# A change to a kernel

A Trainium2 kernel in Tile for eight cores. Each change is traced through the code before it is run; then its result is given, and at the end why.

## The inputs

From the reference program:

~~~python
D_MODEL = 1024
BATCH = 1
SEQ = 512
DEPTH = 2
CHUNK = 64
N_MIXERS = 2
RWKV_HEAD = 64
RWKV_HEADS = D_MODEL // RWKV_HEAD
DECAY_LORA = 64
AAA_LORA = 64
MV_LORA = 32
GATE_LORA = 160
GN_EPS = 64e-5
CONV_WIDTH = 31
FFN_CONV_WIDTH = 3
D_FF = 2816
MEM_TOKENS = 256
XATTN_HEADS = 4
XATTN_HEAD_DIM = D_MODEL // XATTN_HEADS
NORM_EPS = 1e-6
LN_EPS = 1e-5
kernel_name = 'hybrid_rwkv7_conformer_memxattn_trunk'
~~~

The reference program's inputs, by name, type and shape, before any split over the cores:

~~~text
x: bfloat16 [1, 512, 1024]
mem: bfloat16 [1, 256, 1024]
mem_norm_g: bfloat16 [1024]
norm_mix_g: bfloat16 [2, 1024]
norm_xattn_g: bfloat16 [2, 1024]
norm_ffn_g: bfloat16 [2, 1024]
final_norm_g: bfloat16 [1024]
rwkv_mu: bfloat16 [1, 6, 1024]
rwkv_w_r: bfloat16 [1, 1024, 1024]
rwkv_w_k: bfloat16 [1, 1024, 1024]
rwkv_w_v: bfloat16 [1, 1024, 1024]
rwkv_w_o: bfloat16 [1, 1024, 1024]
rwkv_w0: bfloat16 [1, 1024]
rwkv_w1: bfloat16 [1, 1024, 64]
rwkv_w2: bfloat16 [1, 64, 1024]
rwkv_a0: bfloat16 [1, 1024]
rwkv_a1: bfloat16 [1, 1024, 64]
rwkv_a2: bfloat16 [1, 64, 1024]
rwkv_g1: bfloat16 [1, 1024, 160]
rwkv_g2: bfloat16 [1, 160, 1024]
rwkv_k_k: bfloat16 [1, 1024]
rwkv_k_a: bfloat16 [1, 1024]
rwkv_r_k: bfloat16 [1, 16, 64]
rwkv_ln_g: bfloat16 [1, 1024]
rwkv_ln_b: bfloat16 [1, 1024]
rwkv_v0: bfloat16 [0, 1024]
rwkv_v1: bfloat16 [0, 1024, 32]
rwkv_v2: bfloat16 [0, 32, 1024]
conv_w_in: bfloat16 [1, 1024, 2048]
conv_b_in: bfloat16 [1, 2048]
conv_dw: bfloat16 [1, 31, 1024]
conv_dw_b: bfloat16 [1, 1024]
conv_ln_g: bfloat16 [1, 1024]
conv_ln_b: bfloat16 [1, 1024]
conv_w_out: bfloat16 [1, 1024, 1024]
conv_b_out: bfloat16 [1, 1024]
xattn_w_q: bfloat16 [2, 1024, 1024]
xattn_w_kv: bfloat16 [2, 1024, 2048]
xattn_w_o: bfloat16 [2, 1024, 1024]
ffn_w_in: bfloat16 [2, 1024, 5632]
ffn_dw: bfloat16 [2, 3, 5632]
ffn_w_out: bfloat16 [2, 2816, 1024]
~~~

## The kernel

This version passes the check below. Parts that the changes do not touch are left out, as marked.

~~~python
from contextlib import ExitStack
import numpy as np
import ml_dtypes
import concourse.bass as bass
from concourse import mybir
F32 = mybir.dt.float32
BF = mybir.dt.bfloat16
HF = mybir.dt.float16
FR = mybir.dt.float32r
A = mybir.AluOpType
AF = mybir.ActivationFunctionType
AX = mybir.AxisListType
C8 = ("core_a", "core_b", "hbm")
C4 = ("core_a", "core_b")
G8 = [list(range(8))]
EC = float(np.exp(-0.5))
def _dbg(*a):
    pass
def input_shard_spec():
    return {
        "mem": (None, "hbm", None),
        "rwkv_w_r": (None, None, C8),
# ... lines 23 to 41 left out
    ident = np.eye(128)
# ... lines 43 to 59 left out
def kernel(tc, ins, outs):
    nc = tc.nc
    out = outs[0]
    V, S, P, T = nc.vector, nc.scalar, nc.gpsimd, nc.tensor
# ... lines 64 to 66 left out
    ET = mybir.EngineType
    ms_ctx = tc.manual_schedule(engines={ET.Activation, ET.SP, ET.PE, ET.DVE, ET.Pool})
    ctab = nc.inline_tensor(_const_table(), name="ctab")
    NCT = 128 * 5 + 512 + 768 + 128 + 64
    with (
        tc.tile_pool(name="cst", bufs=1) as cp,
        tc.tile_pool(name="big", bufs=3) as bigp,
        tc.tile_pool(name="wrk", bufs=1) as wp,
# ... lines 75 to 78 left out
    ):
        S.preload_act_table_set("natural_log_exp_and_others")
        def dep(inst, prev):
            tc.add_manual_dep(inst.ins, prev.ins.name,
                              mybir.DependencyInfo(mybir.DependencyClass.Sync, mybir.DependencyReason.DATA), reason="gate")
        kp_ = st_l.enter_context(tc.tile_pool(name="wkv", bufs=1))
        ap_ = st_r.enter_context(tc.tile_pool(name="pha", bufs=1, side="right"))
        def ps(nm):
            return pp.tile([128, 512], F32, tag="b", name=nm)
        def psb(nm, dt=HF):
            return pp.tile([128, 1024], dt, tag="b", name=nm)
        def ag(dst, src, pat, kw="repeat"):
            with tc.collective(replica_groups=G8, shared_outs=[dst], sems=1) as cc:
                (recv,) = cc.sems
                inc = cc.remote_dma_broadcast_einops(dst, src, remote_sem=recv, **{kw: pat})
                cc.wait_inc(recv, inc, acquire=[dst])
        def bc(ap, n):
            return ap.unsqueeze(len(ap.shape)).broadcast_to(list(ap.shape) + [n])
        sd = nc.sync.dma_start
        xt = ap_.tile([128, 4, 1024], BF, name="xt")
        xsrc = ins["x"][0].rearrange("(b p) d -> b p d", p=128)
        sd(out=xt[:, 0], in_=xsrc[0])
        CT = cp.tile([128, NCT], BF, name="CT")
# ... lines 102 to 104 left out
        ident = CT[:, 0:128]
        BO = CT[:, 128:256]
        CENT = CT[:, 256:384]
        BOM = CT[:, 384:512]
        ONESD = CT[:, 512:640]
        MA = CT[:, 640:1152]
        LV = [CT[:, 1152 + 128 * l:1152 + 128 * (l + 1)] for l in range(6)]
        LV0T = CT[:, 1920:2048]
        I64 = CT[:, 2048:2112]
        gv = cp.tile([128, 2, 13, 4], BF, name="gv")
# ... lines 115 to 118 left out
        wk0 = ap_.tile([128, 2, 4, 128], BF, name="wk0")
        wr0 = ap_.tile([128, 2, 4, 128], BF, name="wr0")
        wv0 = ap_.tile([128, 2, 4, 128], BF, name="wv0")
        w1w = ap_.tile([128, 2, 4, 64], BF, name="w1w")
        w1a = ap_.tile([128, 2, 4, 64], BF, name="w1a")
        w1g = ap_.tile([128, 2, 4, 160], BF, name="w1g")
        def ldw(t, n):
            sd(out=t[:].rearrange("p a j c -> p a (j c)"), in_=ins[n][0].rearrange("(a p j) c -> p a (j c)", a=2, p=128))
        rows = ap_.tile([48, 128], BF, name="rows")
        V.memset(rows[:], 0.0)
        wag2 = ap_.tile([128, 3, 128], BF, name="wag2")
# ... lines 130 to 148 left out
        def load_xw(l, pool):
            wq = pool.tile([128, 8, 256], BF, tag="wq", name="wq")
            wk = pool.tile([128, 8, 256], BF, tag="wk", name="wk")
            wv = pool.tile([128, 8, 256], BF, tag="wv", name="wv")
            wo = pool.tile([128, 2, 1024], BF, name="wo")
            h256 = (pid // 2) * 256
            def ld_q():
                for a in range(2):
                    yield sd(out=wq[:, a * 4:a * 4 + 4], in_=ins["xattn_w_q"][l, a * 512:a * 512 + 512].rearrange("(p j) e -> p j e", p=128))
            def ld_kv(t, o_):
                for a in range(2):
                    yield sd(out=t[:, a * 4:a * 4 + 4],
                             in_=ins["xattn_w_kv"][l][a * 512:a * 512 + 512, bass.ds(h256 + o_, 256)].rearrange("(p j) e -> p j e", p=128))
            def ld_o():
                yield sd(out=wo[:], in_=ins["xattn_w_o"][l].rearrange("(c p) d -> p c d", p=128))
            return (wq, wk, wv, wo), (ld_q, lambda: ld_kv(wk, 0), lambda: ld_kv(wv, 1024), ld_o)
        def run_ld(fns, gate=None):
            for fn in fns:
                for d_ in fn():
                    if gate is not None:
                        dep(d_, gate)
        def load_win(l, gate=None):
            win = rp.tile([128, 8, 2, 352], BF, tag="win", name="win")
            for a in range(2):
                for g in range(2):
                    d_ = sd(out=win[:, a * 4:a * 4 + 4, g, :],
                            in_=ins["ffn_w_in"][l][a * 512:a * 512 + 512, bass.ds(pid * 352 + g * 2816, 352)].rearrange("(p j) c -> p j c", p=128))
                    if gate is not None:
                        dep(d_, gate)
            return win
        def load_wout(l, mbs, gate=None):
            ts = []
            src = ins["ffn_w_out"][l].rearrange("(r q) d -> q r d", r=8)
            for mb in mbs:
                n = min(128, 352 - mb * 128)
                t = rp.tile([128, 8, 1024], BF, tag=f"wout{mb}", name=f"wout{mb}")
                for q in range(4):
                    d_ = sd(out=t[0:n, 2 * q:2 * q + 2], in_=src[mb * 128:mb * 128 + n, 2 * q:2 * q + 2])
                    if gate is not None:
                        dep(d_, gate)
                ts.append(t)
            return ts
        wrm = cp.tile([128, 512], BF, name="wrm")
        V.memset(wrm[:], 0.0)
        def warm(n, cols=512):
            pw_ = ps("warm")
            for _ in range(n):
                T.matmul(pw_[:, 0:cols], wrm[:, 0:128], wrm[:, 0:cols], start=True, stop=True)
        warm(10)
        eps6 = cp.tile([128, 1], F32, name="eps6")
        V.memset(eps6[:], 1e-6)
        epsgn = cp.tile([128, 1], F32, name="epsgn")
        V.memset(epsgn[:], 64e-5)
        eps5 = cp.tile([128, 1], F32, name="eps5")
        V.memset(eps5[:], 1e-5)
        b10 = cp.tile([128, 1], F32, name="b10")
        V.memset(b10[:], float(10.0 * np.log(2.0)))
        mhalf = cp.tile([128, 4], F32, name="mhalf")
        V.memset(mhalf[:], -0.5)
        one1 = cp.tile([1, 64], BF, name="one1")
        V.memset(one1[:], 1.0)
        hT = ap_.tile([128, 8, 513], HF, name="hT")
        V.memset(hT[:, :, 0:1], 0.0)
        lpay = ap_.tile([128, 3, 64], HF, name="lpay")
        V.memset(lpay[:, 2, :], 0.0)
        scm = kp_.tile([128, 8, 64], BF, name="scm")
        V.memset(scm[:], 1.0)
        V.memset(scm[:, :, 0:1], 0.0)
        PP = kp_.tile([128, 8, 65], F32, name="PP")
        V.memset(PP[:, :, 0:1], 1.0)
        MB = kp_.tile([128, 8, 128], HF, name="MB")
        V.memset(MB[:, 0:2, :], 0.0)
        BZt = kp_.tile([128, 4, 2, 2, 64], HF, name="BZt")
        KZt = kp_.tile([128, 4, 2, 2, 64], HF, name="KZt")
        GT = kp_.tile([128, 8, 2, 64], HF, name="GT")
        HH = kp_.tile([128, 8, 2, 64], F32, name="HH")
        for t in (BZt, KZt, GT, HH):
            P.memset(t[:], 0.0)
        idh = cp.tile([128, 128], HF, name="idh")
        idf = cp.tile([128, 128], F32, name="idf")
        PM = cp.tile([128, 2, 64], F32, name="PM")
        ssA = wp.tile([128, 4], F32, name="ssA")
        rsA = wp.tile([128, 4], F32, name="rsA")
        junk = wp.tile([128, 1024], BF, name="junk")
        junk2 = ap_.tile([128, 1024], BF, tag="t2k", name="junk2")
        def sq_act(b):
            S.activation(junk[:], xt[:, b], AF.Square, accum_out=ssA[:, b:b + 1])
        def sq_dve(b):
            V.scalar_tensor_tensor(junk2[:], xt[:, b], 1.0, xt[:, b], A.mult, A.mult, accum_out=ssA[:, b:b + 1])
        def rsq(b):
            S.activation(rsA[:, b:b + 1], ssA[:, b:b + 1], AF.Ln, bias=eps6[:], scale=1.0 / 1024.0)
            S.activation(rsA[:, b:b + 1], rsA[:, b:b + 1], AF.Exp, scale=-0.5)
        def scl(b):
            V.tensor_scalar(xt[:, b].bitcast(HF), xt[:, b], rsA[:, b:b + 1], None, A.mult)
        def tpo(b):
            hb = xt[:, b].bitcast(HF).rearrange("p (a f j) -> p a f j", a=2, j=4)
            tp = psb(f"tpA{b}")
            for a in range(2):
                for j in range(4):
                    kc = a * 4 + j
                    T.transpose(tp[:, kc * 128:kc * 128 + 128], hb[:, a, :, j], idh[:])
            return tp
        def evA(b, tp, cpy):
            cpy(hT[:, :, 1 + b * 128:1 + b * 128 + 128], tp[:].rearrange("p (k t) -> p k t", k=8))
# ... lines 253 to 275 left out
        gf = cp.tile([128, 2, 13, 4], F32, name="gf")
        gmu = ap_.tile([128, 2, 6, 4], F32, name="gmu")
        gm1 = ap_.tile([128, 2, 6, 4], F32, name="gm1")
# ... lines 279 to 284 left out
        for nm, t, mi_ in (("k", wk0, 2), ("r", wr0, 0), ("v", wv0, 3)):
            prv = ap_.tile([128, 8, 128], HF, name=f"wp_{nm}")
# ... lines 287 to 294 left out
        xw0, xl0 = load_xw(0, ap_)
# ... lines 296 to 300 left out
        memt = xt[:, 0]
        gmem = xt[:, 1]
        def proj(nm, mid=None):
            p_ = ps(f"pj_{nm}")
            cur, prv = wsc[nm]
            for kc in range(8):
                T.matmul(p_[:], prv[:, kc, :], hT[:, kc, 0:512], start=kc == 0, stop=False)
            for kc in range(8):
                if kc == 5 and mid:
                    mid()
                T.matmul(p_[:], cur[:, kc, :], hT[:, kc, 1:513], start=False, stop=kc == 7)
            return p_
        own = ap_.tile([128, 8, 65], HF, name="own")
        V.tensor_copy(own[:], hT[:, :, bass.ds(pid * 64, 65)])
        xx = ap_.tile([128, 8, 64], HF, name="xx")
        V.tensor_tensor(xx[:], own[:, :, 0:64], own[:, :, 1:65], A.subtract)
        og = ap_.tile([128, 8, 64], HF, name="og")
# ... lines 318 to 320 left out
        for nm, i in (("w", 1), ("a", 4), ("g", 5)):
            m = ap_.tile([128, 8, 64], HF, name=f"mx_{nm}")
# ... lines 323 to 329 left out
        pv = cp.tile([128, 48], F32, name="pv")
        V.tensor_copy(pv[:], pv_ps[:, 0:48])
        w0h = cp.tile([128, 4], F32, name="w0h")
# ... lines 333 to 335 left out
        ka1 = cp.tile([128, 1], F32, name="ka1")
# ... lines 337 to 339 left out
        for kc in range(8):
            T.matmul(l1a[0:64, 0:64], w1w[:, kc // 4, kc % 4, :], mix["w"][:, kc, :], start=kc == 0, stop=kc == 7)
        for kc in range(8):
            T.matmul(l1a[64:128, 0:64], w1a[:, kc // 4, kc % 4, :], mix["a"][:, kc, :], start=kc == 0, stop=kc == 7)
        for kc in range(8):
            T.matmul(l1g[:, 0:64], w1g[:, kc // 4, kc % 4, 0:128], mix["g"][:, kc, :], start=kc == 0, stop=kc == 7)
        for kc in range(8):
            T.matmul(l1g[0:32, 64:128], w1g[:, kc // 4, kc % 4, 128:160], mix["g"][:, kc, :], start=kc == 0, stop=kc == 7)
        sqk = kp_.tile([128, 512], BF, tag="s1", name="sqk")
        S.activation(sqk[:], pk[:], AF.Square, scale=w0h[:, 2:3])
        kkn = kp_.tile([128, 512], F32, tag="f1", name="kkn")
# ... lines 351 to 353 left out
        tg = ap_.tile([128, 2, 64], F32, name="tg")
# ... lines 355 to 357 left out
        rk_ = kp_.tile([128, 512], F32, tag="f2", name="rk_")
# ... lines 359 to 364 left out
        lall = ap_.tile([128, 8, 3, 64], HF, name="lall")
        ag(lall[:], lpay[:], "R p c f -> S p R c f")
        S.preload_act_table_set("natural_log_exp_and_others")
        S.activation(rk_[:], rk_[:], AF.Ln, scale=float(2.0 ** 20))
        S.activation(rk_[:], rk_[:], AF.Exp, scale=-0.5, bias=b10[:])
        S.preload_act_table_set("exp_and_others")
        k_bf = kp_.tile([128, 512], HF, tag="s4", name="k_bf")
        ssm = wp.tile([128, 2], F32, name="ssm")
        V.scalar_tensor_tensor(junk[:], memt, 1.0, memt, A.mult, A.mult, accum_out=ssm[:, 0:1])
        V.tensor_scalar(ssm[:, 1:2], ssm[:, 0:1], 1.0 / 1024.0, 1e-6, A.mult, A.add)
        P.tensor_tensor(ssm[:, 0:1], ssm[:, 1:2], mhalf[:, 0:1], A.pow)
        an = kp_.tile([128, 512], HF, name="an")
        V.tensor_tensor(an[:], kkn[:], rk_[:], A.mult)
        V.tensor_copy(idf[:], ident)
        V.tensor_tensor(PM[:, 0], ident[:, 0:64], ident[:, 64:128], A.add)
        V.tensor_scalar(PM[:, 1], PM[:, 0], 1.0 / 1024.0, None, A.mult)
        V.tensor_scalar(PM[:, 0], PM[:, 0], 1.0 / 1024.0, None, A.mult)
        BR = cp.tile([128, 128], BF, name="BR")
        V.tensor_scalar(BR[:], BO, pv[:, 7:8], None, A.mult)
        mb_ = ap_.tile([128, 2, 128, 4], HF, tag="t2k", name="mb_")
        V.scalar_tensor_tensor(mb_[:].rearrange("p a f j -> p (a f j)"), memt, ssm[:, 0:1], gmem, A.mult, A.mult)
        zw = ps("zw")
        za = ps("za")
        zg = ps("zg")
        zwi = []
        def zwa():
            zwi.append(T.matmul(zw[:], wag2[0:64, 0, :], lall[0:64, :, 1, :], start=True, stop=True))
            T.matmul(za[:], wag2[64:128, 0, :], lall[64:128, :, 1, :], start=True, stop=True)
        pr = proj("r", zwa)
        r_bf = kp_.tile([128, 512], HF, name="r_bf")
        run_ld(xl0[1:4], zwi[0])
        sd(out=wag2[:, 1, :], in_=ins["rwkv_g2"][0, 0:128])
        sd(out=wag2[0:32, 2, :], in_=ins["rwkv_g2"][0, 128:160])
        for a in range(2):
            sd(out=gv[:, a, 2:4], in_=ins["norm_xattn_g"][:, a * 512:a * 512 + 512].rearrange("l (p j) -> p l j", p=128))
        xown = cp.tile([128, 512], BF, name="xown")
        for a in range(2):
            sd(out=xown[a * 64:a * 64 + 64, :], in_=ins["x"][0][bass.ds(pid * 64, 64), a * 512:a * 512 + 512])
        w_o = bigp.tile([128, 8, 1024], BF, tag="big", name="w_o")
        for q in range(4):
            sd(out=w_o[:, 2 * q:2 * q + 2], in_=ins["rwkv_w_o"][0].rearrange("(r p) d -> p r d", p=128)[:, 2 * q:2 * q + 2])
        gown = cp.tile([128, 4, 512], BF, name="gown")
# ... lines 407 to 409 left out
        fdr = wp.tile([12, 352], BF, name="fdr")
# ... lines 411 to 414 left out
        lgb = cp.tile([128, 2, 8], BF, name="lgb")
# ... lines 416 to 418 left out
        T.matmul(zg[:], wag2[:, 1, :], lall[:, :, 0, :], start=True, stop=False)
        T.matmul(zg[:], wag2[:, 2, :], lall[:, :, 2, :], start=False, stop=True)
        tw = kp_.tile([128, 512], F32, tag="f1", name="tw")
        S.activation(tw[:], zw[:], AF.Tanh, bias=w0h[:, 0:1], scale=0.5)
        ta = kp_.tile([128, 512], HF, tag="s5", name="ta")
# ... lines 424 to 427 left out
        L = kp_.tile([128, 512], F32, tag="f2", name="L")
        V.tensor_tensor_scan(L[:], scm[:].rearrange("p c t -> p (c t)"), tw[:], 0.0, A.mult, A.add)
        c3 = lambda ap: ap.rearrange("p (c t) -> p c t", c=8)
        Pinv = kp_.tile([128, 512], F32, name="Pinv")
        S.activation(Pinv[:], L[:], AF.Exp, scale=-1.0)
        S.activation(PP[:, :, 1:65], c3(L[:]), AF.Exp)
        PC = PP[:, :, 64:65]
        _dbg(nc, "P", PP[:, :, 1:65])
        an_a = kp_.tile([128, 512], HF, tag="s3", name="an_a")
        V.tensor_scalar(an_a[:], ta[:], -0.5, -0.5, A.mult, A.add)
        bvec = kp_.tile([128, 512], HF, tag="s2", name="bvec")
        V.tensor_tensor(bvec[:], an[:], an_a[:], A.mult)
        bt = kp_.tile([128, 512], FR, name="bt")
        kt = kp_.tile([128, 512], FR, name="kt")
        AR = kp_.tile([128, 4, 2, 128], FR, name="AR")
        q4 = lambda ap: ap.rearrange("p (c q) t -> p c q t", c=4)
        arv = lambda i: AR[:, :, i, :].rearrange("p c (q t) -> p c q t", q=2)
        fac = kp_.tile([128, 512], HF, tag="s1", name="fac")
        P.tensor_scalar(fac[:], ta[:], w0h[:, 3:4], ka1[:], A.mult, A.add)
        kp = kp_.tile([128, 512], HF, tag="kp", name="kp")
        V.tensor_tensor(bt[:], bvec[:], Pinv[:], A.mult)
        P.tensor_tensor(kp[:], k_bf[:], fac[:], A.mult)
        P.tensor_tensor(arv(1), q4(c3(r_bf[:])), q4(PP[:, :, 1:65]), A.mult)
        V.tensor_tensor(arv(0), q4(c3(an[:])), q4(PP[:, :, 0:64]), A.mult)
        P.tensor_tensor(kt[:], kp[:], Pinv[:], A.mult)
        v_bf = kp_.tile([128, 512], HF, name="v_bf")
        S.copy(v_bf[:], pvv[:])
        bh = kp_.tile([128, 512], HF, tag="s5", name="bh")
        kh = kp_.tile([128, 512], HF, name="kh")
        rkp = kp_.tile([128, 512], HF, name="rkp")
        dPC = kp_.tile([128, 8, 64], HF, name="dPC")
        g_bf = kp_.tile([128, 512], HF, name="g_bf")
        S.copy(g_bf[:], zg[:])
        gx = cp.tile([128, 2, 2, 4], F32, name="gx")
        P.tensor_scalar(gx[:], gv[:, :, 2:4], 1.0 / 16.0, None, A.mult)
        def xpre_q(l, xw):
            wq = xw[0]
            wqT = wp.tile([128, 2, 8, 128], BF, name="wqT")
            for ec in range(2):
                tq = psb(f"tq{l}{ec}", BF)
                for kc in range(8):
                    T.transpose(tq[:, kc * 128:kc * 128 + 128], wq[:, kc, ec * 128:ec * 128 + 128], ident)
                S.copy(wqT[:, ec].rearrange("p k t -> p (k t)"), tq[:])
            return wqT
        def xpre_kv(l, xw):
            _, wk, wv, _ = xw
            pkv = ps(f"pkv{l}")
            for w_, o_ in ((wk, 0), (wv, 2)):
                for ec in range(2):
                    for kc in range(8):
                        T.matmul(pkv[:, (o_ + ec) * 128:(o_ + ec) * 128 + 128], w_[:, kc, ec * 128:ec * 128 + 128],
                                 memT[:, kc, :], start=kc == 0, stop=kc == 7)
            kvT = wp.tile([128, 4, 128], HF, name="kvT")
            S.copy(kvT[:].rearrange("p c m -> p (c m)"), pkv[:])
            return kvT
        def xpre_a(l, wqT, kvT, parts=(0, 1), Ao=None):
            if Ao is None:
                Ao = wp.tile([128, 8, 128], HF, name="Ao")
            for a in parts:
                pA = ps(f"pA{l}{a}")
                for j in range(4):
                    kc = a * 4 + j
                    for ec in range(2):
                        T.matmul(pA[:, j * 128:j * 128 + 128], wqT[:, ec, kc, :], kvT[:, ec, :], start=ec == 0, stop=ec == 1)
                for j in range(4):
                    S.activation(Ao[:, a * 4 + j], pA[:, j * 128:j * 128 + 128], AF.Copy, scale=gx[:, a, l, j:j + 1])
            return Ao
        def xpre_b(l, xw, kvT):
            wo = xw[3]
            Bo = wp.tile([128, 1024], HF, name="Bo")
            for a in range(2):
                pB = ps(f"pB{l}{a}")
                for ec in range(2):
                    T.matmul(pB[:], kvT[:, 2 + ec, :], wo[:, ec, a * 512:a * 512 + 512], start=ec == 0, stop=ec == 1)
                S.copy(Bo[:, a * 512:a * 512 + 512], pB[:])
            return Bo
        def gather_ab(Ao, Bo):
            Aall = bigp.tile([128, 8, 8, 128], HF, tag="big", name="Aall")
            Ball = bigp.tile([128, 8, 1024], HF, tag="big", name="Ball")
            with tc.collective(replica_groups=G8, shared_outs=[Aall[:], Ball[:]], sems=2) as cc:
                i0 = cc.remote_dma_broadcast_einops(Aall[:].rearrange("p r k m -> p r (k m)"), Ao[:].rearrange("p k m -> p (k m)"),
                                                    remote_sem=cc.sems[0], repeat="R p f -> S p R f")
                i1 = cc.remote_dma_broadcast_einops(Ball[:], Bo[:], remote_sem=cc.sems[1], repeat="R p f -> S p R f")
                cc.wait_inc(cc.sems[0], i0, acquire=[Aall[:]])
                cc.wait_inc(cc.sems[1], i1, acquire=[Ball[:]])
            return Aall, Ball
        AB = kp_.tile([128, 2, 4, 2, 128], HF, name="AB")
        AK = kp_.tile([128, 2, 4, 2, 128], HF, name="AK")
        AZt = kp_.tile([128, 4, 2, 2, 64], HF, name="AZt")
        Vt = kp_.tile([128, 4, 2, 64], HF, name="Vt")
        m4 = MA.rearrange("p (c a t) -> p c a t", c=2, a=2)
        def amat_mm(g, src):
            pb2 = [ps(f"a{g}{h}") for h in range(2)]
            for c in (2 * g, 2 * g + 1):
                for h in range(2):
                    hs = slice(h * 64, h * 64 + 64)
                    T.matmul(pb2[h][:, (c % 2) * 256:(c % 2) * 256 + 256], src[hs, c * 128:c * 128 + 128],
                             AR[hs, c].rearrange("p a t -> p (a t)"), start=True, stop=True)
            return [p_[:].rearrange("p (c a t) -> p c a t", c=2, a=2) for p_ in pb2]
        def aktmp():
            return kp_.tile([128, 2, 2, 128], F32, tag="aktmp", bufs=2, name="aktmp")
        def amat_k(g):
            p4 = amat_mm(g, kt)
            for h in range(2):
                t_ = aktmp()
                S.copy(t_[:], p4[h])
                P.tensor_tensor(AK[:, h, 2 * g:2 * g + 2], t_[:], m4, A.mult)
# ... lines 535 to 553 left out
        for c in range(4):
            T.transpose(t2[:, c * 128:c * 128 + 128], v_bf[:, c * 128:c * 128 + 128], idh[:])
        memT = wp.tile([128, 8, 128], HF, name="memT")
        tpm = psb("tpM")
        for a in range(2):
            for j in range(4):
                kc = a * 4 + j
                T.transpose(tpm[:, kc * 128:kc * 128 + 128], mb_[:, a, :, j], idh[:])
        S.copy(AZt[:, :, :, 0, :].rearrange("p c h j -> p (c h) j"), t1[:].rearrange("p (m j) -> p m j", m=8))
        S.copy(Vt[:].rearrange("p c h j -> p (c h j)"), t2[:, 0:512])
        S.copy(memT[:].rearrange("p k m -> p (k m)"), tpm[:])
        P.tensor_tensor(c3(bh[:]), c3(bt[:].bitcast(F32)), PC.broadcast_to([128, 8, 64]), A.mult)
        P.tensor_tensor(c3(kh[:]), c3(kt[:].bitcast(F32)), PC.broadcast_to([128, 8, 64]), A.mult)
        P.tensor_tensor(dPC[:], I64.unsqueeze(1).broadcast_to([128, 8, 64]), PC.broadcast_to([128, 8, 64]), A.mult)
        P.tensor_tensor(rkp[:], r_bf[:], kp[:], A.mult)
        _dbg(nc, "AB", AB[:])
        TT = [kp_.tile([128, 4, 128], HF, name=f"TT{g}") for g in range(2)]
        TD = [kp_.tile([128, 4, 128], HF, name=f"TD{g}") for g in range(2)]
        WW = [kp_.tile([128, 4, 128], HF, name=f"WW{g}") for g in range(2)]
        mb4 = lambda m: m.unsqueeze(1).broadcast_to([128, 4, 128])
        fl = lambda t: t.rearrange("p i t -> p (i t)")
        def mm_w(g, l):
            pw = ps(f"pw{l}{g}")
            for i in range(4):
                sl = pw[:, i * 128:i * 128 + 128]
                T.matmul(sl, AB[:, g, i, 0, :], TT[g][:, i, :], start=True, stop=l > 1)
                if l == 1:
                    T.matmul(sl, AB[:, g, i, 0, :], ident, start=False, stop=True)
            return pw
        def ev_w(g, l, pw, dst):
            V.tensor_tensor(dst[g][:], pw[:].rearrange("p (i t) -> p i t", i=4), mb4(LV[l]), A.mult)
        for g in range(2):
            ev_w(g, 0, pnm[g], TT)
        pws = [mm_w(0, 1), mm_w(1, 1)]
# ... lines 588 to 590 left out
        wqT0 = xpre_q(0, xw0)
        side = {}
        def s_a(a):
            side["Ao"] = xpre_a(0, wqT0, side["kv"], (a,), side.get("Ao"))
        def s_b():
            side["Bo"] = xpre_b(0, xw0, side["kv"])
        def s_t(src, dst, nm):
            t_ = psb(nm)
            for c in range(4):
                T.transpose(t_[:, c * 128:c * 128 + 128], src[:, c * 128:c * 128 + 128], idh[:])
            for q in range(2):
                qs = slice(q * 64, q * 64 + 64)
                S.copy(dst[qs, :, :, q, :].rearrange("p c h j -> p (c h) j"), t_[qs, 0:512].rearrange("p (m j) -> p m j", m=8))
        def s_z():
            pz = ps("pz")
            for c in range(4):
                for h in range(2):
                    m = 2 * c + h
                    T.matmul(pz[:, m * 64:m * 64 + 64], AK[:, h, c, 0, :], Vt[:, c, h, :], start=True, stop=True)
            S.copy(AZt[:, :, :, 1, :].rearrange("p c h j -> p (c h) j"), pz[:].rearrange("p (m j) -> p m j", m=8))
        def s_k():
            side["kv"] = xpre_kv(0, xw0)
        sides = {1: [lambda: amat_k(0), s_k],
                 2: [lambda: amat_k(1), lambda: s_t(bh, BZt, "tkb")],
                 3: [lambda: s_t(kh, KZt, "tkk"), s_z],
                 4: [lambda: s_a((0)), lambda: s_a((1))],
# ... lines 617 to 645 left out
        rp = st_r.enter_context(tc.tile_pool(name="wo", bufs=1, side="right", reuse_waits="tile"))
        win0 = load_win(0)
        wout0 = load_wout(0, (0, 1))
        pbon = ps("pbon")
        T.matmul(pbon[:], BR[:], rkp[:], start=True, stop=True)
        bon = kp_.tile([128, 512], HF, tag="s3", name="bon")
        lgt = kp_.tile([128, 512], HF, tag="s4", name="lgt")
        pg = ps("pg")
        for h in range(2):
            hs = slice(h * 64, h * 64 + 64)
            T.matmul(pg[hs, :], ident[:, hs], dPC[:].rearrange("p c j -> p (c j)"), start=True, stop=False)
        V.tensor_tensor(bon[:], pbon[:], v_bf[:], A.mult)
        TATV = kp_.tile([128, 4, 2, 2, 64], HF, name="TATV")
        for g in range(2):
            pa = ps(f"pta{g}")
            for i in range(4):
                T.matmul(pa[:, i * 128:i * 128 + 128], TD[g][:, i, :],
                         AZt[:, i, g].rearrange("p z j -> p (z j)"), start=True, stop=True)
            (V.tensor_copy if g else S.copy)(TATV[:, :, g].rearrange("p c z j -> p c (z j)"), pa[:].rearrange("p (c x) -> p c x", c=4))
        ph = ps("ph")
        pr2 = ps("pr2")
        py0 = ps("py0")
        HS = [slice(0, 64), slice(64, 128)]
        for h in range(2):
            for c in range(4):
                T.matmul(pg[HS[h], c * 128:c * 128 + 128], TATV[:, c, h, 0, :], BZt[:, c, h].rearrange("p q j -> p (q j)"), start=False, stop=c == 3)
        S.copy(GT[HS[0], :, 0, :], pg[HS[0]].rearrange("p (c j) -> p c j", c=8))
        V.tensor_copy(GT[HS[1], :, 1, :], pg[HS[1]].rearrange("p (c j) -> p c j", c=8))
        for h in range(2):
            for c in range(4):
                for q in range(2):
                    ck = 2 * c + q
                    T.matmul(ph[HS[h], ck * 64:ck * 64 + 64], BZt[:, c, h, q, :], TATV[:, c, h, 1, :], start=True, stop=False)
                    T.matmul(ph[HS[h], ck * 64:ck * 64 + 64], KZt[:, c, h, q, :], Vt[:, c, h, :], start=False, stop=True)
        for h in range(2):
            V.tensor_copy(MB[HS[h], 1, h * 64:h * 64 + 64], ph[HS[h], 0:64])
        for h in range(2):
            S.copy(HH[HS[h], :, h, :], ph[HS[h]].rearrange("p (c j) -> p c j", c=8))
# ... lines 684 to 686 left out
        def step(c):
            pm = ps(f"pm{c}")
            T.matmul(pm[:, 0:128], GT[:, c].rearrange("p h j -> p (h j)"), MB[:, c, :], start=True, stop=True)
            V.tensor_tensor(MB[:, c + 1, :], pm[:, 0:128], HH[:, c].rearrange("p h j -> p (h j)"), A.add)
        step(1)
        V.tensor_scalar(bon[:], bon[:], pv[:, 5:6], None, A.add)
        R2 = kp_.tile([128, 512], HF, name="R2")
# ... lines 694 to 699 left out
        y0 = kp_.tile([128, 512], F32, tag="f2", name="y0")
        S.copy(y0[:], py0[:])
        S.preload_act_table_set("natural_log_exp_and_others")
        yo = wp.tile([128, 8, 64], HF, name="yo")
        yof = yo[:].rearrange("p c t -> p (c t)")
        pyh, pch, rg, yb = {}, {}, {}, {}
        ybt = kp_.tile([128, 512], HF, tag="s1", name="ybt")
        sqt = kp_.tile([128, 512], BF, tag="s2", name="sqt")
        rgt = kp_.tile([128, 512], F32, tag="f1", name="rgt")
        ynt = kp_.tile([128, 512], HF, tag="kp", name="ynt")
        HQ = [slice(0, 256), slice(256, 512)]
        def y_mm(q):
            pyh[q] = ps(f"py{q}")
            for c in range(4):
                ck = 4 * q + c
                T.matmul(pyh[q][:, c * 64:c * 64 + 64], MB[:, ck, :], R2[:, ck * 64:ck * 64 + 64], start=True, stop=True)
        def y_b(q):
            yb[q] = ybt[:, HQ[q]]
            V.tensor_tensor(yb[q], pyh[q][:, 0:256], y0[:, q * 256:q * 256 + 256], A.add)
            pch[q] = ps(f"pc{q}")
            T.matmul(pch[q][:, 0:256], CENT, yb[q], start=True, stop=True)
        def y_v(q):
            sq_ = sqt[:, HQ[q]]
            S.activation(sq_, pch[q][:, 0:256], AF.Square)
            pv_ = ps(f"pvar{q}")
            T.matmul(pv_[:, 0:256], BOM, sq_, start=True, stop=True)
            rg[q] = rgt[:, HQ[q]]
            S.activation(rg[q], pv_[:, 0:256], AF.Ln, bias=epsgn[:])
            S.activation(rg[q], rg[q], AF.Exp, scale=-0.5)
        def y_o(q):
            qs = slice(q * 256, q * 256 + 256)
            yn = ynt[:, HQ[q]]
            V.tensor_tensor(yn, pch[q][:, 0:256], rg[q], A.mult)
            V.tensor_tensor(yn, yn, lgt[:, qs], A.mult)
            V.tensor_tensor(yof[:, qs], yn, bon[:, qs], A.add)
        step(2)
        V.tensor_tensor(bon[:], bon[:], g_bf[:], A.mult)
# ... lines 737 to 742 left out
        V.tensor_scalar(lgt[:], g_bf[:], pv[:, 4:5], None, A.mult)
# ... lines 744 to 755 left out
        xres = cp.tile([128, 512], F32, name="xres")
        onesf = cp.tile([128, 128], F32, name="onesf")
        P.memset(onesf[:], 1.0)
        def sumsq(tag):
            ss = wp.tile([128, 1], F32, name="ss")
            S.activation(junk[:, 0:512], xres[:], AF.Square, accum_out=ss[:])
            return ss
        def rs_own(tag, ss):
            pss = ps(f"pss{tag}")
            T.matmul(pss[:, 0:1], PM[:].rearrange("p a t -> p (a t)"), ss[:], start=True, stop=True)
            rs = wp.tile([128, 1], F32, name="rs")
            S.activation(rs[:], pss[:, 0:1], AF.Ln, bias=eps6[:])
            S.activation(rs[:], rs[:], AF.Exp, scale=-0.5)
            return rs
        def tok_mm(p_, lhs_list, rhs_fn, extra=None):
            n = len(lhs_list)
            for i, l_ in enumerate(lhs_list):
                for a in range(2):
                    T.matmul(p_[a * 64:a * 64 + 64, :], l_(a), rhs_fn(i, a), start=i == 0, stop=(i == n - 1) and extra is None)
            if extra is not None:
                for a in range(2):
                    T.matmul(p_[a * 64:a * 64 + 64, :], extra[0], extra[1](a), start=False, stop=True)
        def xpose4(src_fn, nm, dt=HF):
            tp = psb(nm, dt)
            for j in range(4):
                T.transpose(tp[:, j * 128:j * 128 + 128], src_fn(j), ident if dt == BF else idh[:])
            return tp[:, 0:512].rearrange("p (j q) -> p j q", j=4)
        def xattn(l, AB_):
            Aall, Ball = AB_
            xT = []
            xhi = lt.tile([128, 128, 4], BF, name="xb0")
            xlo = lt.tile([128, 128, 4], BF, name="xb1")
# ... lines 788 to 791 left out
            for i in range(2):
                xT.append(lt.tile([128, 4, 128], BF, name=f"xT{i}"))
# ... lines 794 to 808 left out
            mx = [lt.tile([128, 1], F32, name=f"mx{h_}") for h_ in H2]
            nb = [lt.tile([128, 1], F32, name=f"nb{h_}") for h_ in H2]
            sm = [lt.tile([128, 1], F32, name=f"sm{h_}") for h_ in H2]
            pe = [lt.tile([128, 256], HF, name=f"pe{h_}") for h_ in H2]
            pT = [lt.tile([128, 2, 128], HF, name=f"pT{h_}") for h_ in H2]
# ... lines 814 to 831 left out
        def norm_gather(tag, gi):
            ss = sumsq(tag)
            xb = lt.tile([128, 128, 4], BF, name="xb0")
            V.tensor_tensor(xb[:].rearrange("p f j -> p (f j)"), xres[:], gown[:, gi, :], A.mult)
            dg = lt.tile([128, 64], F32, name="dg")
# ... lines 837 to 840 left out
            rsT = lt.tile([128, 64], F32, name="rsT")
            S.activation(rsT[:], prs[:, 0:64], AF.Ln, bias=eps6[:])
            S.activation(rsT[:], rsT[:], AF.Exp, scale=-0.5)
            hTo = lt.tile([128, 2, 4, 64], HF, name="hTo")
            V.tensor_tensor(hTo[:].rearrange("p a j t -> p j a t"), tp.rearrange("p j (a t) -> p j a t", a=2),
                            rsT[:].unsqueeze(1).unsqueeze(1).broadcast_to([128, 4, 2, 64]), A.mult)
            hA = lt.tile([128, 8, 8, 64], HF, tag="hA", name="hA")
# ... lines 848 to 850 left out
        fdw = cp.tile([128, 3, 12], F32, name="fdw")
# ... lines 852 to 858 left out
        def ffn(l, win, wout, hA, mid):
            uTs = []
            for mb in range(3):
# ... lines 862 to 865 left out
                u = lt.tile([128, 8, 64], HF, tag="fu", bufs=3, name="u")
                if n < 128:
                    V.memset(u[n:128], 0.0)
                for g in range(2 if mb < 2 else 1):
# ... lines 870 to 874 left out
                    acc = lt.tile([128, 512], F32, tag="facc", bufs=3, name="acc")
# ... lines 876 to 879 left out
                sg = lt.tile([128, 512], F32, tag="fsg", bufs=2, name="sg")
# ... lines 881 to 883 left out
                else:
                    pq = []
                    for q in range(2):
# ... lines 887 to 890 left out
                        acc = lt.tile([128, 256], F32, tag=f"facq{q}", name="acc")
# ... lines 892 to 900 left out
                uT = lt.tile([128, 8, 64], HF, tag="uT", bufs=3, name="uT")
# ... lines 902 to 917 left out
        yT = wp.tile([128, 8, 64], HF, name="yT")
        ag(yT[:], yo[:], "R p S f -> S p R f", "rearrange")
        st_l.close()
        lt = st_l.enter_context(tc.tile_pool(name="late", bufs=1, reuse_waits="tile"))
# ... lines 922 to 933 left out
        cwi = lt.tile([128, 8, 2, 128], BF, name="cwi")
# ... lines 935 to 941 left out
        NPE = 23
        diag = lt.tile([128, NPE, 128], BF, name="diag")
        dwb = cp.tile([128, 32], BF, name="dwb")
# ... lines 945 to 950 left out
        bout = lt.tile([1, 1024], BF, tag="wv", name="bout")
        sd(out=bout[:], in_=ins["conv_b_out"][:, :])
        cwo = bigp.tile([128, 8, 1024], BF, tag="big", name="cwo")
        def mid0(g0):
            for q in range(4):
                d_ = sd(out=cwo[:, 2 * q:2 * q + 2], in_=ins["conv_w_out"][0].rearrange("(r p) d -> p r d", p=128)[:, 2 * q:2 * q + 2])
                dep(d_, g0)
# ... lines 958 to 972 left out
        sig = lt.tile([128, 512], F32, name="sig")
        S.activation(sig[:], cps[0][:], AF.Sigmoid, bias=pv[:, 9:10])
        S.preload_act_table_set("natural_log_exp_and_others")
        up = lt.tile([128, 542], HF, name="up")
# ... lines 977 to 982 left out
        cacc = lt.tile([128, 512], F32, tag="fsg", bufs=2, name="cacc")
# ... lines 984 to 986 left out
        uc = lt.tile([128, 8, 64], HF, name="uc")
        V.tensor_tensor(uc[:].rearrange("p c t -> p (c t)"), pdw[:], cacc[:], A.add)
        ucT = lt.tile([128, 8, 64], HF, name="ucT")
# ... lines 990 to 996 left out
        xc = lt.tile([128, 8, 64], HF, name="xc")
        V.tensor_tensor(xc[:], ucT[:], pmn[:, 0:64].unsqueeze(1).broadcast_to([128, 8, 64]), A.subtract)
        sqc = lt.tile([128, 8, 64], HF, name="sqc")
# ... lines 1000 to 1003 left out
        rln = lt.tile([128, 64], F32, name="rln")
        S.activation(rln[:], pvr[:, 0:64], AF.Ln, bias=eps5[:])
        rlh = lt.tile([128, 64], HF, name="rlh")
# ... lines 1007 to 1010 left out
        scv = lt.tile([128, 8, 64], HF, name="scv")
# ... lines 1012 to 1032 left out
        fo = lt.tile([128, 512], BF, name="fo")
        fall = [lt.tile([128, 8, 256], BF, tag=("wq", "wk")[q], name=f"fall{q}") for q in range(2)]
# ... lines 1035 to 1047 left out
~~~

## The check

Each version is built for the chip and then run in the instruction-level simulator with its race detector on. The run must end, and the outputs must be finite and agree with the reference within bounds. A version can fail by a data race, a semaphore race, a deadlock, NaN or inf, wrong values, a read of memory that it has not written, or a refusal by the build. The simulator fills memory that was never written with NaN and refuses most reads of bytes that still belong to an earlier tile. Tile gives a tile its slot at its first write; tiles of one tag take their slots in the order in which the code first writes them, while other ready work may be reordered; a deadlock over slots is found when the kernel is built. The race detector takes semaphore waits and drains, with what follows from them, as order. Queue order serves between TensorE's matmuls and transposes, except in the row-tile case below; on another engine it does not order a compute instruction's write after an earlier compute instruction's read, whatever the distance. It also counts as data races, when nothing orders them, two engines on one PSUM bank and 32-partition quadrant, reads included; two matmuls from different row tiles of one tiling mode into one bank and quadrant; and two Pool instructions in which different Q7 cores both read or both write the same 16 partitions, the cores being counted from each operand's start partition. A wait on an engine's compute instruction covers its earlier compute instructions. Most reads of SBUF or PSUM bytes last written under another tensor's name are refused, padding included.

## Change 1, to the kernel above

~~~diff
--- before.py
+++ after.py
@@ -369,32 +369,26 @@
         S.activation(rk_[:], rk_[:], AF.Exp, scale=-0.5, bias=b10[:])
         S.preload_act_table_set("exp_and_others")
         k_bf = kp_.tile([128, 512], HF, tag="s4", name="k_bf")
+        an = kp_.tile([128, 512], HF, name="an")
+        V.tensor_tensor(an[:], kkn[:], rk_[:], A.mult)
         ssm = wp.tile([128, 2], F32, name="ssm")
         V.scalar_tensor_tensor(junk[:], memt, 1.0, memt, A.mult, A.mult, accum_out=ssm[:, 0:1])
         V.tensor_scalar(ssm[:, 1:2], ssm[:, 0:1], 1.0 / 1024.0, 1e-6, A.mult, A.add)
         P.tensor_tensor(ssm[:, 0:1], ssm[:, 1:2], mhalf[:, 0:1], A.pow)
-        an = kp_.tile([128, 512], HF, name="an")
-        V.tensor_tensor(an[:], kkn[:], rk_[:], A.mult)
-        V.tensor_copy(idf[:], ident)
-        V.tensor_tensor(PM[:, 0], ident[:, 0:64], ident[:, 64:128], A.add)
-        V.tensor_scalar(PM[:, 1], PM[:, 0], 1.0 / 1024.0, None, A.mult)
-        V.tensor_scalar(PM[:, 0], PM[:, 0], 1.0 / 1024.0, None, A.mult)
-        BR = cp.tile([128, 128], BF, name="BR")
-        V.tensor_scalar(BR[:], BO, pv[:, 7:8], None, A.mult)
         mb_ = ap_.tile([128, 2, 128, 4], HF, tag="t2k", name="mb_")
-        V.scalar_tensor_tensor(mb_[:].rearrange("p a f j -> p (a f j)"), memt, ssm[:, 0:1], gmem, A.mult, A.mult)
+        mbf = mb_[:].rearrange("p a f j -> p (a f j)")
+        V.tensor_scalar(xt[:, 2].bitcast(HF), memt, ssm[:, 0:1], None, A.mult)
         zw = ps("zw")
         za = ps("za")
-        zg = ps("zg")
         zwi = []
         def zwa():
             zwi.append(T.matmul(zw[:], wag2[0:64, 0, :], lall[0:64, :, 1, :], start=True, stop=True))
             T.matmul(za[:], wag2[64:128, 0, :], lall[64:128, :, 1, :], start=True, stop=True)
         pr = proj("r", zwa)
         r_bf = kp_.tile([128, 512], HF, name="r_bf")
-        run_ld(xl0[1:4], zwi[0])
         sd(out=wag2[:, 1, :], in_=ins["rwkv_g2"][0, 0:128])
         sd(out=wag2[0:32, 2, :], in_=ins["rwkv_g2"][0, 128:160])
+        run_ld(xl0[1:4], zwi[0])
         for a in range(2):
             sd(out=gv[:, a, 2:4], in_=ins["norm_xattn_g"][:, a * 512:a * 512 + 512].rearrange("l (p j) -> p l j", p=128))
         xown = cp.tile([128, 512], BF, name="xown")
@@ -416,8 +410,6 @@
         sd(out=lgb[:, 0], in_=ins["conv_ln_g"][0].rearrange("(r p) -> p r", p=128))
         sd(out=lgb[:, 1], in_=ins["conv_ln_b"][0].rearrange("(r p) -> p r", p=128))
         pvv = proj("v")
-        T.matmul(zg[:], wag2[:, 1, :], lall[:, :, 0, :], start=True, stop=False)
-        T.matmul(zg[:], wag2[:, 2, :], lall[:, :, 2, :], start=False, stop=True)
         tw = kp_.tile([128, 512], F32, tag="f1", name="tw")
         S.activation(tw[:], zw[:], AF.Tanh, bias=w0h[:, 0:1], scale=0.5)
         ta = kp_.tile([128, 512], HF, tag="s5", name="ta")
@@ -427,6 +419,7 @@
         V.tensor_scalar(tw[:], tw[:], -0.5 * EC, -0.5 * EC, A.mult, A.add)
         L = kp_.tile([128, 512], F32, tag="f2", name="L")
         V.tensor_tensor_scan(L[:], scm[:].rearrange("p c t -> p (c t)"), tw[:], 0.0, A.mult, A.add)
+        V.tensor_tensor(mbf, xt[:, 2].bitcast(HF), gmem, A.mult)
         c3 = lambda ap: ap.rearrange("p (c t) -> p c t", c=8)
         Pinv = kp_.tile([128, 512], F32, name="Pinv")
         S.activation(Pinv[:], L[:], AF.Exp, scale=-1.0)
@@ -450,33 +443,49 @@
         P.tensor_tensor(arv(1), q4(c3(r_bf[:])), q4(PP[:, :, 1:65]), A.mult)
         V.tensor_tensor(arv(0), q4(c3(an[:])), q4(PP[:, :, 0:64]), A.mult)
         P.tensor_tensor(kt[:], kp[:], Pinv[:], A.mult)
+        V.tensor_copy(idf[:], ident)
+        V.tensor_tensor(PM[:, 0], ident[:, 0:64], ident[:, 64:128], A.add)
+        V.tensor_scalar(PM[:, 1], PM[:, 0], 1.0 / 1024.0, None, A.mult)
+        V.tensor_scalar(PM[:, 0], PM[:, 0], 1.0 / 1024.0, None, A.mult)
+        BR = cp.tile([128, 128], BF, name="BR")
+        V.tensor_scalar(BR[:], BO, pv[:, 7:8], None, A.mult)
         v_bf = kp_.tile([128, 512], HF, name="v_bf")
         S.copy(v_bf[:], pvv[:])
+        memT = wp.tile([128, 8, 128], HF, name="memT")
+        tpm = psb("tpM")
+        for a in range(2):
+            for j in range(4):
+                kc = a * 4 + j
+                T.transpose(tpm[:, kc * 128:kc * 128 + 128], mb_[:, a, :, j], idh[:])
         bh = kp_.tile([128, 512], HF, tag="s5", name="bh")
         kh = kp_.tile([128, 512], HF, name="kh")
         rkp = kp_.tile([128, 512], HF, name="rkp")
         dPC = kp_.tile([128, 8, 64], HF, name="dPC")
         g_bf = kp_.tile([128, 512], HF, name="g_bf")
-        S.copy(g_bf[:], zg[:])
         gx = cp.tile([128, 2, 2, 4], F32, name="gx")
         P.tensor_scalar(gx[:], gv[:, :, 2:4], 1.0 / 16.0, None, A.mult)
-        def xpre_q(l, xw):
+        def xpre_q(l, xw, copy=True):
             wq = xw[0]
             wqT = wp.tile([128, 2, 8, 128], BF, name="wqT")
+            fs = []
             for ec in range(2):
                 tq = psb(f"tq{l}{ec}", BF)
                 for kc in range(8):
                     T.transpose(tq[:, kc * 128:kc * 128 + 128], wq[:, kc, ec * 128:ec * 128 + 128], ident)
-                S.copy(wqT[:, ec].rearrange("p k t -> p (k t)"), tq[:])
-            return wqT
-        def xpre_kv(l, xw):
-            _, wk, wv, _ = xw
-            pkv = ps(f"pkv{l}")
-            for w_, o_ in ((wk, 0), (wv, 2)):
+                fs.append(lambda ec=ec, tq=tq: S.copy(wqT[:, ec].rearrange("p k t -> p (k t)"), tq[:]))
+                if copy:
+                    fs[-1]()
+            return wqT if copy else (wqT, fs)
+        def xpre_kv(l, xw, halves=(0, 1), pkv=None):
+            if pkv is None:
+                pkv = ps(f"pkv{l}")
+            for i in halves:
                 for ec in range(2):
                     for kc in range(8):
-                        T.matmul(pkv[:, (o_ + ec) * 128:(o_ + ec) * 128 + 128], w_[:, kc, ec * 128:ec * 128 + 128],
+                        T.matmul(pkv[:, (2 * i + ec) * 128:(2 * i + ec) * 128 + 128], xw[1 + i][:, kc, ec * 128:ec * 128 + 128],
                                  memT[:, kc, :], start=kc == 0, stop=kc == 7)
+            if 1 not in halves:
+                return pkv
             kvT = wp.tile([128, 4, 128], HF, name="kvT")
             S.copy(kvT[:].rearrange("p c m -> p (c m)"), pkv[:])
             return kvT
@@ -553,19 +562,19 @@
             T.transpose(t1[:, c * 128:c * 128 + 128], AR[:, c, 0, :].bitcast(F32), idf[:])
         for c in range(4):
             T.transpose(t2[:, c * 128:c * 128 + 128], v_bf[:, c * 128:c * 128 + 128], idh[:])
-        memT = wp.tile([128, 8, 128], HF, name="memT")
-        tpm = psb("tpM")
-        for a in range(2):
-            for j in range(4):
-                kc = a * 4 + j
-                T.transpose(tpm[:, kc * 128:kc * 128 + 128], mb_[:, a, :, j], idh[:])
+        zg = ps("zg")
+        T.matmul(zg[:], wag2[:, 1, :], lall[:, :, 0, :], start=True, stop=False)
+        T.matmul(zg[:], wag2[:, 2, :], lall[:, :, 2, :], start=False, stop=True)
+        S.copy(memT[:].rearrange("p k m -> p (k m)"), tpm[:])
+        wqT0 = xpre_q(0, xw0, False)
+        pkv0 = xpre_kv(0, xw0, (0,))
         S.copy(AZt[:, :, :, 0, :].rearrange("p c h j -> p (c h) j"), t1[:].rearrange("p (m j) -> p m j", m=8))
         S.copy(Vt[:].rearrange("p c h j -> p (c h j)"), t2[:, 0:512])
-        S.copy(memT[:].rearrange("p k m -> p (k m)"), tpm[:])
         P.tensor_tensor(c3(bh[:]), c3(bt[:].bitcast(F32)), PC.broadcast_to([128, 8, 64]), A.mult)
         P.tensor_tensor(c3(kh[:]), c3(kt[:].bitcast(F32)), PC.broadcast_to([128, 8, 64]), A.mult)
         P.tensor_tensor(dPC[:], I64.unsqueeze(1).broadcast_to([128, 8, 64]), PC.broadcast_to([128, 8, 64]), A.mult)
         P.tensor_tensor(rkp[:], r_bf[:], kp[:], A.mult)
+        S.copy(g_bf[:], zg[:])
         _dbg(nc, "AB", AB[:])
         TT = [kp_.tile([128, 4, 128], HF, name=f"TT{g}") for g in range(2)]
         TD = [kp_.tile([128, 4, 128], HF, name=f"TD{g}") for g in range(2)]
@@ -584,14 +593,15 @@
             V.tensor_tensor(dst[g][:], pw[:].rearrange("p (i t) -> p i t", i=4), mb4(LV[l]), A.mult)
         for g in range(2):
             ev_w(g, 0, pnm[g], TT)
+        for f_ in wqT0[1]:
+            f_()
         pws = [mm_w(0, 1), mm_w(1, 1)]
         for g in range(2):
             V.tensor_tensor(TD[g][:], AB[:, g, :, 0, :], mb4(LV0T), A.mult)
             ev_w(g, 1, pws[g], WW)
-        wqT0 = xpre_q(0, xw0)
         side = {}
         def s_a(a):
-            side["Ao"] = xpre_a(0, wqT0, side["kv"], (a,), side.get("Ao"))
+            side["Ao"] = xpre_a(0, wqT0[0], side["kv"], (a,), side.get("Ao"))
         def s_b():
             side["Bo"] = xpre_b(0, xw0, side["kv"])
         def s_t(src, dst, nm):
@@ -608,12 +618,13 @@
                     m = 2 * c + h
                     T.matmul(pz[:, m * 64:m * 64 + 64], AK[:, h, c, 0, :], Vt[:, c, h, :], start=True, stop=True)
             S.copy(AZt[:, :, :, 1, :].rearrange("p c h j -> p (c h) j"), pz[:].rearrange("p (m j) -> p m j", m=8))
-        def s_k():
-            side["kv"] = xpre_kv(0, xw0)
-        sides = {1: [lambda: amat_k(0), s_k],
-                 2: [lambda: amat_k(1), lambda: s_t(bh, BZt, "tkb")],
-                 3: [lambda: s_t(kh, KZt, "tkk"), s_z],
-                 4: [lambda: s_a((0)), lambda: s_a((1))],
+        side["kv"] = xpre_kv(0, xw0, (1,), pkv0)
+        s_t(bh, BZt, "tkb")
+        s_t(kh, KZt, "tkk")
+        sides = {1: [lambda: amat_k(0)],
+                 2: [lambda: amat_k(1)],
+                 3: [lambda: s_a(0), s_z],
+                 4: [lambda: s_a(1)],
                  5: [s_b]}
         for l in range(1, 6):
             if l < 5:
@@ -645,16 +656,17 @@
         st_r.close()
         rp = st_r.enter_context(tc.tile_pool(name="wo", bufs=1, side="right", reuse_waits="tile"))
         win0 = load_win(0)
-        wout0 = load_wout(0, (0, 1))
+        wout0 = load_wout(0, (0,))
         pbon = ps("pbon")
         T.matmul(pbon[:], BR[:], rkp[:], start=True, stop=True)
         bon = kp_.tile([128, 512], HF, tag="s3", name="bon")
         lgt = kp_.tile([128, 512], HF, tag="s4", name="lgt")
-        pg = ps("pg")
+        pg = [ps(f"pg{h}") for h in range(2)]
         for h in range(2):
             hs = slice(h * 64, h * 64 + 64)
-            T.matmul(pg[hs, :], ident[:, hs], dPC[:].rearrange("p c j -> p (c j)"), start=True, stop=False)
+            T.matmul(pg[h][hs, :], ident[:, hs], dPC[:].rearrange("p c j -> p (c j)"), start=True, stop=False)
         V.tensor_tensor(bon[:], pbon[:], v_bf[:], A.mult)
+        V.tensor_scalar(bon[:], bon[:], pv[:, 5:6], None, A.add)
         TATV = kp_.tile([128, 4, 2, 2, 64], HF, name="TATV")
         for g in range(2):
             pa = ps(f"pta{g}")
@@ -662,34 +674,37 @@
                 T.matmul(pa[:, i * 128:i * 128 + 128], TD[g][:, i, :],
                          AZt[:, i, g].rearrange("p z j -> p (z j)"), start=True, stop=True)
             (V.tensor_copy if g else S.copy)(TATV[:, :, g].rearrange("p c z j -> p c (z j)"), pa[:].rearrange("p (c x) -> p c x", c=4))
-        ph = ps("ph")
+        V.tensor_tensor(bon[:], bon[:], g_bf[:], A.mult)
+        V.tensor_scalar(lgt[:], g_bf[:], pv[:, 4:5], None, A.mult)
+        ph = [ps(f"ph{h}") for h in range(2)]
         pr2 = ps("pr2")
         py0 = ps("py0")
         HS = [slice(0, 64), slice(64, 128)]
         for h in range(2):
             for c in range(4):
-                T.matmul(pg[HS[h], c * 128:c * 128 + 128], TATV[:, c, h, 0, :], BZt[:, c, h].rearrange("p q j -> p (q j)"), start=False, stop=c == 3)
-        S.copy(GT[HS[0], :, 0, :], pg[HS[0]].rearrange("p (c j) -> p c j", c=8))
-        V.tensor_copy(GT[HS[1], :, 1, :], pg[HS[1]].rearrange("p (c j) -> p c j", c=8))
+                T.matmul(pg[h][HS[h], c * 128:c * 128 + 128], TATV[:, c, h, 0, :], BZt[:, c, h].rearrange("p q j -> p (q j)"), start=False, stop=c == 3)
+        S.copy(GT[HS[0], :, 0, :], pg[0][HS[0]].rearrange("p (c j) -> p c j", c=8))
+        V.tensor_copy(GT[HS[1], :, 1, :], pg[1][HS[1]].rearrange("p (c j) -> p c j", c=8))
         for h in range(2):
             for c in range(4):
                 for q in range(2):
                     ck = 2 * c + q
-                    T.matmul(ph[HS[h], ck * 64:ck * 64 + 64], BZt[:, c, h, q, :], TATV[:, c, h, 1, :], start=True, stop=False)
-                    T.matmul(ph[HS[h], ck * 64:ck * 64 + 64], KZt[:, c, h, q, :], Vt[:, c, h, :], start=False, stop=True)
+                    T.matmul(ph[h][HS[h], ck * 64:ck * 64 + 64], BZt[:, c, h, q, :], TATV[:, c, h, 1, :], start=True, stop=False)
+                    T.matmul(ph[h][HS[h], ck * 64:ck * 64 + 64], KZt[:, c, h, q, :], Vt[:, c, h, :], start=False, stop=True)
         for h in range(2):
-            V.tensor_copy(MB[HS[h], 1, h * 64:h * 64 + 64], ph[HS[h], 0:64])
+            (V.tensor_copy if h else S.copy)(HH[HS[h], :, h, :], ph[h][HS[h]].rearrange("p (c j) -> p c j", c=8))
         for h in range(2):
-            S.copy(HH[HS[h], :, h, :], ph[HS[h]].rearrange("p (c j) -> p c j", c=8))
+            V.tensor_copy(MB[HS[h], 1, h * 64:h * 64 + 64], HH[HS[h], 0, h, :])
         for h in range(2):
             for c in range(4):
                 T.matmul(pr2[HS[h], c * 128:c * 128 + 128], TATV[:, c, h, 0, :], AB[:, h, c, 1, :], start=True, stop=True)
         def step(c):
             pm = ps(f"pm{c}")
-            T.matmul(pm[:, 0:128], GT[:, c].rearrange("p h j -> p (h j)"), MB[:, c, :], start=True, stop=True)
+            i_ = T.matmul(pm[:, 0:128], GT[:, c].rearrange("p h j -> p (h j)"), MB[:, c, :], start=True, stop=True)
+            if c == 1:
+                wout0.extend(load_wout(0, (1,), i_))
             V.tensor_tensor(MB[:, c + 1, :], pm[:, 0:128], HH[:, c].rearrange("p h j -> p (h j)"), A.add)
         step(1)
-        V.tensor_scalar(bon[:], bon[:], pv[:, 5:6], None, A.add)
         R2 = kp_.tile([128, 512], HF, name="R2")
         V.tensor_tensor(R2[:].rearrange("p (c t) -> p c t", c=4), pr2[:].rearrange("p (c t) -> p c t", c=4), AR[:, :, 1, :].bitcast(F32), A.add)
         for h in range(2):
@@ -721,6 +736,7 @@
         def y_v(q):
             sq_ = sqt[:, HQ[q]]
             S.activation(sq_, pch[q][:, 0:256], AF.Square)
+            V.tensor_tensor(ynt[:, HQ[q]], pch[q][:, 0:256], lgt[:, HQ[q]], A.mult)
             pv_ = ps(f"pvar{q}")
             T.matmul(pv_[:, 0:256], BOM, sq_, start=True, stop=True)
             rg[q] = rgt[:, HQ[q]]
@@ -729,18 +745,15 @@
         def y_o(q):
             qs = slice(q * 256, q * 256 + 256)
             yn = ynt[:, HQ[q]]
-            V.tensor_tensor(yn, pch[q][:, 0:256], rg[q], A.mult)
-            V.tensor_tensor(yn, yn, lgt[:, qs], A.mult)
+            V.tensor_tensor(yn, yn, rg[q], A.mult)
             V.tensor_tensor(yof[:, qs], yn, bon[:, qs], A.add)
         step(2)
-        V.tensor_tensor(bon[:], bon[:], g_bf[:], A.mult)
         y_mm(0)
         warm(1, 256)
         step(3)
         warm(1, 384)
         y_b(0)
         step(4)
-        V.tensor_scalar(lgt[:], g_bf[:], pv[:, 4:5], None, A.mult)
         y_v(0)
         warm(1, 256)
         step(5)
~~~

### Trace

1. The hunks in order.
 - `an` is computed earlier on DVE. The `idf`, `PM` and `BR` writes move to after `kt`.
 - `mb_` now comes from two DVE ops staged through `xt[:, 2].bitcast(HF)`. `zg` leaves its early place, and the `wag2` DMAs go ahead of `run_ld`.
 - The `zg` matmuls leave the end of `proj("v")`. `mbf` is written after the scan. `tpM` and `memT` move up.
 - `xpre_q` can defer its copies. `xpre_kv` can run by halves with `pkv` held open.
 - After `t2` come `zg`, the `memT` copy, `tq00`, `tq01` and half of `pkv0`. `g_bf` is copied later.
 - The `wqT` copies follow `ev_w(…,0)`. `s_t` for `bh` and `kh` runs before the loop, and `sides` is thinned.
 - `wout0` is split: block 1 is loaded in `step(1)` behind a gate.
 - `pg` and `ph` become two PSUM tiles each. `HH` feeds `MB`. The `bon` and `lgt` products move up.
 - `ynt` takes `lgt` before `rg`.

2. Staging in `xt[:, 2]`. Does anything still need those bytes? `scl(2)` wrote them as HF and `tpo(2)` transposes them. The new write is in the same tile, so the write-after-read against PE is a recorded dependency. `memt` is slice 0 and `gmem` slice 1, so neither is overwritten. Lines 296 to 300 are left out, but they lead into `memt` and `gmem`. BF in, HF out, [128,1024] on both sides, and ssm[:, 0:1] is an F32 [P,1] scalar. `mbf` covers 2·128·4 = 1024 elements, and DVE writes every byte of `mb_` before `tpM` reads it. Its tag `t2k` was held by `junk2`, whose last writer `sq_dve` is far earlier. This closes on the tile dependencies.

3. Moved constants. `idf` is first read in the printed code by the `t1` transposes, after the new write. `PM` is first read in `rs_own`, and `BR` by `pbon`. All three writes come before those reads in code, so the read-after-write is recorded. The Pool instruction order is unchanged, so no new pair of Pool instructions meets.

4. `wag2`. The DMAs into `wag2[:, 1]` and `wag2[0:32, 2]` now go out without waiting behind the loads gated on `zwi[0]`. Could they meet the reads of `wag2[…, 0, :]` in `zwa`? The free ranges are 0:128 against 128:384, which are disjoint. Rows 32:128 of index 2 were read by the old `zg` too; their zero write falls in left-out lines and is not altered here. `zg` follows both DMAs in code.

5. PSUM slots up to `pkv0`. A tile of 2 KiB takes a bank, so at most 8 exist. At `pkv0` the possible holders include `pnm[0]`, `pnm[1]`, `t1`, `t2`, `tpM`, `zg`, `tq00`, `tq01` and `pkv0`, which is nine already. Does PE block for ever? `pkv0`'s matmul reads `memT`, and `S.copy(memT…, tpm)` stands in the ACT queue ahead of the `t1` copies. Its producer is the `tpM` transposes, earlier on PE. So `tpM` is freed without any later PE instruction and eight of these remain. `t1` and `t2` are freed by ACT copies, and `pnm` by `ev_w` on DVE; neither needs a later PE result. No cycle.

6. The held tiles after that. The `tq` copies stand in the ACT queue behind `AZt`, `Vt` and `g_bf`, all of whose producers precede them on PE. Two `pws` tiles can take the `pnm` slots. `pkv0` stays through half 1, which adds columns 256 to 511: i=1, ec=0 gives (2+0)·128 = 256, and ec=1 gives 384. The second half's `start` clears only bits in the bank. The Trainium skill's PSUM page says the data stay, and the groups of columns 0 to 255 are already closed. `kvT` then copies all 512 columns, each written. `tkb` and `tkk` find slots released by `t1`, `t2`, `zg` and the `tq` tiles.

7. The interfaces. `xpre_q(0, xw0, False)` returns `(wqT, fs)`; `s_a` takes `wqT0[0]`, and the loop runs `wqT0[1]`. Each lambda binds `ec` and `tq` by default arguments, so both halves go to their own place. With the defaults, `xpre_kv` covers both halves and returns `kvT`. `halves=(0,)` returns `pkv`. `xw[1]` is `wk` and `xw[2]` is `wv`, as before.

8. The sides. `s_z` needs `AK` from `amat_k(0)` and `amat_k(1)`, in sides 1 and 2, and it runs in side 3. `s_a` needs `kv`, set before the loop. `s_b` stays in 5. `s_t(bh…)` reads `bh` and `kh`, which Pool writes earlier in code, and the `BZt` and `KZt` memsets are earlier still. The loop body is left out; a one-entry list already existed at 5.

9. `pg` and `ph`. PE first-write order is `pbon`, `pg0`, `pg1`, `pta0`, `pta1`, `ph0`, `ph1`, `pr2`, then `pm1`. That is eight before `pm1`. `pbon` is freed by DVE `bon`, and the `pta` tiles by the TATV copies. None of these waits on `pm1`. `py0` is named earlier but matmul'd later, so it holds nothing yet.
 `pg[h]` opens with an N=512 identity matmul on `HS[h]`. Later matmuls without `start` add on 128-column pieces, c=0 to 3, all 512 columns with bits set. Only `HS[h]` of each tile is read, and those partitions are written.

10. `MB` from `HH`. For h=0 ACT writes `HH[0:64, :, 0, :]`, and for h=1 DVE writes `HH[64:128, :, 1, :]`. DVE then reads `HH[HS[h], 0, h, :]`, which is `ph` columns 0:64, the same values as before. Index 0 of dim 1 is chunk 0. The cross-engine read is a tile dependency, and the DVE-to-DVE one is too.

11. `wout0`. `load_wout(0, (1,), i_)` returns a list, so `extend` yields [block 0, block 1]. `i_` is an instruction as `zwi[0]` is. Can the gate on SP deadlock? `step(1)`'s matmul needs `GT` and `MB`, and so `BZt`, `Vt` and `AK`; no DMA placed behind this one feeds them. The tag `wout1` is unchanged, so SBUF does not grow.

12. `bon` and `lgt`. (`pbon`·v + pv5)·g is the same expression. `g_bf` is copied from `zg` long before. `lgt` sits on tag `s4`, whose `k_bf` was last read for `kp`.

13. `y_v`. ACT `Square` and DVE `tensor_tensor` now both read `pch[q][:, 0:256]`: one bank, the same quadrants. The PSUM page counts even two reads as a collision. Does anything order them? They are accesses of one tile by two engines, which Tile serializes as a same-bank pair, so DVE waits for ACT. `ynt` (tag `kp`) is written first here and finished in `y_o`; `kp`'s readers `kt` and `rkp` are earlier. The product order only changes fp16 rounding: `pch`·`lgt`·`rg` is the same, and its intermediate is of moderate size.

14. Weighing. No step leads to a failure. The riskiest new access is the double read of `pch` in step 13, closed by the same-bank serialization within a tile. Next is the nine-tile point of step 5, closed by the `memT` copy's place in the ACT queue. The left-out loop body and amat lines leave a small remainder. The forecast is a pass.

Verdict before the run: it passes the check (chance of passing: 86 in 100).

### Result

The version passed the check.

## Why change 1 passed

A near version read memory that it had not written, or went out of bounds:

~~~text
concourse.bass_interp.WorkerFailure: Worker process crashed during simulation: 1 (exit code 1), 2 (exit code 1), 3 (exit code 1), 4 (exit code 1), 5 (exit code 1), 6 (exit code 1), 7 (exit code 1), 8 (exit code 1)
Worker 1 raised RuntimeError: Attempt to read data for sbuf tensor memT_531 (id: 87) accessed memory that's uninitialized
(The other workers' errors are in this exception's `raised`, and on stderr.)
~~~

From that version to this one:

~~~diff
--- before.py
+++ after.py
@@ -378,5 +378,5 @@
         mb_ = ap_.tile([128, 2, 128, 4], HF, tag="t2k", name="mb_")
         mbf = mb_[:].rearrange("p a f j -> p (a f j)")
-        V.tensor_tensor(xt[:, 2], memt, gmem, A.mult)
+        V.tensor_scalar(xt[:, 2].bitcast(HF), memt, ssm[:, 0:1], None, A.mult)
         zw = ps("zw")
         za = ps("za")
@@ -420,5 +420,5 @@
         L = kp_.tile([128, 512], F32, tag="f2", name="L")
         V.tensor_tensor_scan(L[:], scm[:].rearrange("p c t -> p (c t)"), tw[:], 0.0, A.mult, A.add)
-        V.tensor_scalar(mbf, xt[:, 2], ssm[:, 0:1], None, A.mult)
+        V.tensor_tensor(mbf, xt[:, 2].bitcast(HF), gmem, A.mult)
         c3 = lambda ap: ap.rearrange("p (c t) -> p c t", c=8)
         Pinv = kp_.tile([128, 512], F32, name="Pinv")
@@ -566,7 +566,7 @@
         T.matmul(zg[:], wag2[:, 1, :], lall[:, :, 0, :], start=True, stop=False)
         T.matmul(zg[:], wag2[:, 2, :], lall[:, :, 2, :], start=False, stop=True)
+        S.copy(memT[:].rearrange("p k m -> p (k m)"), tpm[:])
         wqT0 = xpre_q(0, xw0, False)
         pkv0 = xpre_kv(0, xw0, (0,))
-        S.copy(memT[:].rearrange("p k m -> p (k m)"), tpm[:])
         S.copy(AZt[:, :, :, 0, :].rearrange("p c h j -> p (c h) j"), t1[:].rearrange("p (m j) -> p m j", m=8))
         S.copy(Vt[:].rearrange("p c h j -> p (c h j)"), t2[:, 0:512])
~~~

The change could most easily have broken at `memT`. `pkv0 = xpre_kv(0, xw0, (0,))` now stands after the `zg` matmuls and the transposes of `xpre_q`, well before the loop, and its matmuls take `memT[:, kc, :]` as the moving operand. `memT` is written only by `S.copy(memT[:].rearrange("p k m -> p (k m)"), tpm[:])`. In this version that copy is traced before `pkv0`, so Tile records a read after a write, and PE waits for ACT.

The near version had the copy one line after `pkv0`. Its message names `memT_531` as uninitialized. Tile takes dependencies from the order in which the code traces the accesses, so the matmul there had no earlier writer to wait for and the copy became a later write. The message names the tensor and not the instruction; the `pkv0` matmuls are the only printed reads of `memT` ahead of the copy there.

The rule that decides is that a consumer waits only for writes traced before it. It comes from Tile's dependency tracking, and the message shows the consequence. In the kernel before the change the copy also stood ahead of its reader, since `s_k` called `xpre_kv` only in `sides`.

The other two differing hunks move the `ssm` scale ahead of the `gmem` product; both forms write all of `mb_` before `tpM`, so they do not bear on this message.

The trace in hindsight. Step 1 holds the deciding fact, since it lists the `memT` copy ahead of `pkv0`, but draws nothing from it. Step 5 is true but asks about slots and not about first write before first read: it places the copy only ahead of the `t1` copies, which also holds in the near version that failed. Steps 2, 4 and 8 leaned on left-out lines: 296 to 300, the zero write of `wag2`, and the loop body. The pass settles, for the check, the nine-tile doubt of step 5, the gate of step 11 and the double read of `pch` in step 13; chip behaviour is not run.

To carry over. When a consumer is hoisted in a Tile kernel, check that the line that writes each of its operands is still traced before it; a copy left one line below gives the read no writer to wait for, and the read meets unwritten memory.
